# Transformer block with differential and top-k sparse attention and gated FFN

A Trainium2 kernel in Tile, and a series of changes to it. Each change is traced through the code, then its result is given.

The kernel runs one block over 1024 tokens: norm and projections, an indexer whose top-256 scores become `bias`, differential attention (`br` 0), sparse attention (`br` 1), gated mixing and a gated FFN. Most products are computed as float32r high and low halves by `split`, with the passes in `PASS`. Attention walks a list of 96 units; at step `i` each unit runs the stages whose lag matches, so scores, softmax, transposes, value products and stores of different units overlap. Matmuls and transposes write the PSUM tags `mm`, `tr` and `big`, two slots each; the vector and scalar engines drain them and, with GpSimd, work in SBUF, and DMAs carry heads, weights and spills. Order comes from tracked tile accesses and from slots that are freed after a tile's last reader.

## The inputs

The reference program's inputs, by name, type and shape:

~~~text
x: float32 [1, 1024, 1024]
positions: int32 [1, 1024]
norm_mix_g: float32 [1, 1024]
w_in: float32 [1, 1024, 5416]
idx_k_norm_g: float32 [1, 32]
idx_k_norm_b: float32 [1, 32]
diff_lambda_q1: float32 [1, 64]
diff_lambda_k1: float32 [1, 64]
diff_lambda_q2: float32 [1, 64]
diff_lambda_k2: float32 [1, 64]
diff_subln_g: float32 [1, 128]
gate_b: float32 [1, 2048]
w_branch_dsa: float32 [1, 512, 1024]
w_branch_diff: float32 [1, 512, 1024]
w_out: float32 [1, 1024, 1024]
norm_ffn_g: float32 [1, 1024]
w_ffn_in: float32 [1, 1024, 5632]
w_ffn_out: float32 [1, 2816, 1024]
norm_final_g: float32 [1024]
~~~

## The kernel

This version passes the check below.

~~~python
import math
from contextlib import ExitStack
import concourse.bass as bass
import concourse.tile as tile
from concourse import mybir
from concourse._compat import with_exitstack
F32 = mybir.dt.float32
F32R = mybir.dt.float32r
BF = mybir.dt.bfloat16
I32 = mybir.dt.int32
AF = mybir.ActivationFunctionType
OP = mybir.AluOpType
AX = mybir.AxisListType
PSUM = bass.MemoryType.PSUM
DRAM = bass.MemoryType.DRAM
P = 128
S = 1024
D = 1024
NT = S // P
KC = D // P
F = 2816
NF = F // P
N_TOP = 256
DROP = 2
LAM_INIT = 0.8 - 0.6 * math.exp(-0.3 * 0)
EPS = 1e-6
SUB_EPS = 1e-5
BIG = 1e30
FILL = -3.4028235e38
GONE = -3.3e38
FREQ = [1.0, 0.1939227432012558, 0.03760603070259094, 0.007292664609849453,
        0.0014142135623842478, 0.00027424818836152554, 5.3182957344688475e-05,
        1.0313385246263351e-05]
def _pi_parts():
    v, parts = 2.0 * math.pi, []
    for _ in range(4):
        e = math.floor(math.log2(v)) - 7
        p = math.floor(v / 2.0 ** e) * 2.0 ** e
        parts.append(p)
        v -= p
    return parts
@with_exitstack
def block_kernel(ctx, tc, x, pos, g_mix, w_qk, w_v, q_scale, w_idx, w_gate, ikg, ikb, lams, sub_g, gate_b,
                 w_bdsa, w_bdiff, w_out, g_ffn, w_ffi, w_ffo, g_fin, out):
    nc = tc.nc
    V, A, G, T = nc.vector, nc.scalar, nc.gpsimd, nc.tensor
    const = ctx.enter_context(tc.tile_pool(name="const", bufs=1))
    dram = ctx.enter_context(tc.tile_pool(name="scratch", bufs=1, space=DRAM))
    ps = ctx.enter_context(tc.tile_pool(name="ps", bufs=2, space=PSUM))
    small = ctx.enter_context(tc.tile_pool(name="small", bufs=10))
    def mm_bank():
        return ps.tile([P, 512], F32, name="mm")
    def tr_bank():
        return ps.tile([P, 4, P], F32, name="tr")
    def big_bank():
        return ps.tile([P, 2, 512], F32, name="big")
    ident = const.tile([P, P], F32, name="ident")
    caus = const.tile([P, P], F32, name="caus")
    G.memset(caus, 0.0)
    G.memset(ident, 1.0)
    G.affine_select(ident, ident, pattern=[[-1, P]], compare_op=OP.is_equal, fill=0.0, base=0,
                    channel_multiplier=1)
    G.affine_select(caus, caus, pattern=[[-1, P]], compare_op=OP.is_ge, fill=BIG, base=0,
                    channel_multiplier=1)
    def column(src, n, name):
        t = const.tile([P, n], F32, name=name)
        nc.sync.dma_start(t, src)
        return t
    def row(src, n, name, pool=const):
        t = pool.tile([P, n], F32, name=name, bufs=1)
        nc.sync.dma_start(t, bass.AP(tensor=src.tensor, offset=src.offset, ap=[[0, P], [1, n]]))
        return t
    nhalf = const.tile([P, NT], F32, name="nhalf")
    G.memset(nhalf, -0.5)
    def rsqrt(dst, ssq, n, eps):
        k = ssq.shape[-1]
        v = small.tile([P, NT], F32, name="rs_v")
        V.tensor_scalar(v[:, :k], ssq, 1.0 / n, eps, op0=OP.mult, op1=OP.add)
        G.tensor_tensor(dst, v[:, :k], nhalf[:, :k], op=OP.pow)
    def split(hi, lo, src, lo_eng):
        A.activation(hi, src, AF.Copy)
        lo_eng.tensor_sub(lo, src, hi.bitcast(F32))
    qk_hi = [dram.tile([64, 16, S], F32, name=f"qkh{g}") for g in range(2)]
    qk_lo = [dram.tile([64, 16, S], F32, name=f"qkl{g}") for g in range(2)]
    v_dr = dram.tile([NT, P, 512], F32, name="vdr")
    vs_dr = dram.tile([NT, P, 1024], F32, name="vsdr")
    o_dr = [dram.tile([4, P, S], F32, name=f"odr{a}") for a in range(2)]
    gate_dr = [dram.tile([P, S], F32, name=f"gdr{c}") for c in range(16)]
    mb_dr = [dram.tile([P, S], F32, name=f"mbdr{c}") for c in range(KC)]
    PASS = ((0, 0), (1, 0), (0, 1))
    class Weights:
        def __init__(self, pool, raw, n):
            self.pool, self.raw, self.n = pool, raw, n
        def get(self, src, lo_eng=G, raw=None):
            w = src.shape[-1]
            if raw is None:
                raw = self.pool.tile([P, 1024], F32, name="raw", bufs=self.raw)
            nc.sync.dma_start(raw[:, :w], src)
            hi = self.pool.tile([P, 1024], F32R, name="whi", bufs=self.n)
            lo = self.pool.tile([P, 1024], F32R, name="wlo", bufs=self.n)
            split(hi[:, :w], lo[:, :w], raw[:, :w], lo_eng)
            return hi, lo
    def norm(pool, xt, grow, **kw):
        h = pool.tile([P, D], F32, **(kw or {"name": "h"}))
        sq = small.tile([P, 1], F32, name="ssq")
        A.activation(h, xt, AF.Square, accum_out=sq)
        r = small.tile([P, 1], F32, name="rstd")
        rsqrt(r, sq, D, EPS)
        V.scalar_tensor_tensor(h, xt, r, grow, op0=OP.mult, op1=OP.mult)
        return h
    def to_T(h, hi, lo, wide=False):
        if wide:
            pt = big_bank().rearrange("p u (j c) -> p (u j) c", j=4)
            for k in range(KC):
                T.transpose(pt[:, k, :], h[:, k * P:(k + 1) * P], ident)
            split(hi, lo, pt, V)
            return
        for q in range(2):
            pt = tr_bank()
            for j in range(4):
                k = q * 4 + j
                T.transpose(pt[:, j, :], h[:, k * P:(k + 1) * P], ident)
            split(hi[:, q * 4:q * 4 + 4, :], lo[:, q * 4:q * 4 + 4, :], pt, V)
    def halves(i):
        ext = (i + 1) * P
        return (1, ext) if ext <= 512 else (2, ext // 2)
    ph = ExitStack()
    bs = ExitStack()
    bp = bs.enter_context(tc.tile_pool(name="bias", bufs=1, side="right"))
    bias = [bp.tile([P, (i + 1) * P], BF, name=f"bias{i}") for i in range(NT)]
    for i in range(2):
        if i:
            G.memset(bias[i][:, :i * P], 0.0)
        V.tensor_copy(bias[i][:, i * P:], caus)
    hp = ph.enter_context(tc.tile_pool(name="hT", bufs=1))
    hT = [hp.tile([P, KC, S], F32R, name="hT_hi"), hp.tile([P, KC, S], F32R, name="hT_lo")]
    kst_p = ph.enter_context(tc.tile_pool(name="work", bufs=1))
    work = {i: kst_p.tile([P, (i + 1) * P], F32, name=f"score{i}") for i in range(2, NT)}
    wp1 = ph.enter_context(tc.tile_pool(name="w1", bufs=1))
    W = Weights(wp1, 2, 4)
    def rope(eng, pool, xv, tabs, half, **kw):
        x1, x2 = xv[..., 0:half], xv[..., half:2 * half]
        shp = list(x1.shape)
        a = pool.tile([shp[0], 2] + shp[1:], F32, name="rope_a", **kw)
        b = pool.tile([shp[0], 2] + shp[1:], F32, name="rope_b", **kw)
        eng.tensor_mul(a[:, 0], x1, tabs[0])
        eng.tensor_mul(a[:, 1], x2, tabs[1])
        eng.tensor_mul(b[:, 0], x2, tabs[2])
        eng.tensor_mul(b[:, 1], x1, tabs[3])
        eng.tensor_add(x1, a[:, 0], b[:, 0])
        eng.tensor_add(x2, a[:, 1], b[:, 1])
    late = ExitStack()
    ip = late.enter_context(tc.tile_pool(name="idx", bufs=2))
    kst = ip.tile([P, S], F32R, name="kst", bufs=1)
    IX = ip.tile([P, NT, 296], F32, name="ix", bufs=1)
    def idx_proj(t):
        pt = mm_bank()
        n = 0
        for k in range(KC):
            for a, b in PASS:
                T.matmul(pt[:, :296], lhsT=hT[a][:, k, t * P:(t + 1) * P],
                         rhs=wi[k // 2][b][:, (k % 2) * 296:(k % 2) * 296 + 296],
                         start=n == 0, stop=n == 23)
                n += 1
        A.activation(IX[:, t, :], pt[:, :296], AF.Copy)
    def idx_keys(rp):
        kx = IX[:, :, 256:288]
        bc = [P, NT, 32]
        mu = small.tile([P, NT], F32, name="mu")
        V.tensor_reduce(mu, kx, axis=AX.X, op=OP.add)
        V.tensor_scalar(mu, mu, 1.0 / 32, None, op0=OP.mult)
        V.tensor_sub(kx, kx, mu[:, :, None].to_broadcast(bc))
        kj = sp.tile([P, 512], F32, name="xx", bufs=4)[:, :256].rearrange("p (t d) -> p t d", t=NT)
        V.tensor_mul(kj, kx, kx)
        kvar = small.tile([P, NT], F32, name="kvar")
        V.tensor_reduce(kvar, kj, axis=AX.X, op=OP.add)
        kr = small.tile([P, NT], F32, name="krs")
        rsqrt(kr, kvar, 32, EPS)
        V.tensor_mul(kx, kx, kr[:, :, None].to_broadcast(bc))
        V.tensor_mul(kx, kx, kg[:, None, :].to_broadcast(bc))
        V.tensor_add(kx, kx, kb[:, None, :].to_broadcast(bc))
        tabs = [tb[:, :, j:j + 1, :].to_broadcast([P, NT, 9, 4]) for tb in (csI, snI) for j in range(2)]
        rope(V, rp, IX[:, :, 0:288].rearrange("p t (m d) -> p t m d", d=32), tabs, 4)
        V.tensor_scalar(IX[:, :, 288:296], IX[:, :, 288:296], 1.0 / 16, None, op0=OP.mult)
        V.tensor_scalar(IX[:, DROP, 288:296], IX[:, DROP, 288:296], -1.0, None, op0=OP.mult)
    def idx_kT(g):
        k4 = ip.tile([P, 4, 4, 32], F32, name="q4", bufs=1)
        A.activation(k4, IX[:, 4 * g:4 * g + 4, None, 256:288].to_broadcast([P, 4, 4, 32]), AF.Copy)
        tr = tr_bank()
        for j in range(4):
            T.transpose(tr[:, j, :], k4[:, j].rearrange("p a b -> p (a b)"), ident)
        ksl = kst[:, g * 512:(g + 1) * 512]
        tf = tr.rearrange("p a b -> p (a b)")
        A.activation(ksl, tf, AF.Copy)
        for q0 in (32, 96):
            V.tensor_sub(ksl[q0:q0 + 32], tf[q0:q0 + 32], ksl[q0:q0 + 32].bitcast(F32))
    ready = {"t": 1}
    def idx_q(t, g, qst):
        q4 = ip.tile([P, 4, 4, 32], F32, name="q4", bufs=1)
        A.activation(q4, IX[:, t, g * P:(g + 1) * P].rearrange("p (h d) -> p h d", h=4)
                     [:, :, None, :].to_broadcast([P, 4, 4, 32]), AF.Copy)
        tr = tr_bank()
        for j in range(4):
            T.transpose(tr[:, j, :], q4[:, j].rearrange("p a b -> p (a b)"), ident)
        A.activation(qst[:, 4 * g:4 * g + 4, :], tr, AF.Copy)
        V.tensor_sub(qst[64:128, 4 * g:4 * g + 4, :], tr[64:128],
                     qst[64:128, 4 * g:4 * g + 4, :].bitcast(F32))
    def logits_gen():
        nq = None
        for t in range(2, NT):
            ext = (t + 1) * P
            ix = IX[:, t, :]
            if nq is None:
                nq = ip.tile([P, 8, P], F32R, name="qst")
                idx_q(t, 0, nq)
                idx_q(t, 1, nq)
            qst = nq
            nh, w = halves(t)
            for h in range(8):
                lg = big_bank()
                for u in range(nh):
                    T.matmul(lg[:, u, :w], lhsT=qst[:, h, :], rhs=kst[:, u * w:(u + 1) * w],
                             start=True, stop=True)
                rl = ip.tile([P, S], F32, name="rl")
                rv = rl[:, :ext]
                A.activation(rv.rearrange("p (u w) -> p u w", u=nh), lg[:, :nh, :w], AF.Relu)
                if t == DROP:
                    rv = rv[:, ::-1]
                wh = ix[:, 288 + h:289 + h]
                if h == 0:
                    V.tensor_scalar(work[t], rv, wh, None, op0=OP.mult)
                else:
                    V.scalar_tensor_tensor(work[t], rv, wh, work[t], op0=OP.mult, op1=OP.add)
                if h in (3, 5) and t + 1 < NT:
                    if h == 3:
                        nq = ip.tile([P, 8, P], F32R, name="qst")
                    idx_q(t + 1, (h - 3) // 2, nq)
                if h == 7 and t == DROP:
                    G.affine_select(work[t][:, :P], work[t][:, :P], pattern=[[1, P]],
                                    compare_op=OP.is_ge, fill=-FILL, base=1 - P, channel_multiplier=1)
                    ready["t"] = t
                elif h == 7:
                    G.affine_select(work[t][:, t * P:], work[t][:, t * P:], pattern=[[-1, P]],
                                    compare_op=OP.is_ge, fill=FILL, base=0, channel_multiplier=1)
                    ready["t"] = t
                yield ext * 1.3e-3 + 0.06
    def topk_gen():
        for t in range(2, NT):
            while ready["t"] < t:
                yield None
            ext = (t + 1) * P
            for _ in range((ext - N_TOP if t == DROP else N_TOP) // 8):
                m8 = small.tile([P, 8], F32, name="m8")
                tc.keep_in_program_order(V.max(m8, work[t]))
                V.match_replace(work[t], m8, work[t], GONE)
                yield ext * 2.2e-3 + 0.3
            if t == DROP:
                V.tensor_scalar(bias[t], work[t][:, ::-1], GONE, BIG, op0=OP.is_equal, op1=OP.mult)
            else:
                V.tensor_scalar(bias[t], work[t], GONE, BIG, op0=OP.not_equal, op1=OP.mult)
            yield ext * 1.2e-3
    lg_it, tk_it = logits_gen(), topk_gen()
    debt = {"us": 0.0}
    def pump(us, lg):
        debt["us"] += us
        for _ in range(lg):
            c = next(lg_it, None)
            if c is None:
                break
            debt["us"] -= c
        while debt["us"] > 0:
            c = next(tk_it, None)
            if c is None:
                debt["us"] = 0.0
                break
            debt["us"] -= c
    with tc.tile_pool(name="xin", bufs=2) as xp:
        xts = {}
        def load_x(i):
            xts[i] = xp.tile([P, D], F32, name="xt")
            nc.sync.dma_start(xts[i], x[i * P:(i + 1) * P, :])
        load_x(0)
        grow = row(g_mix, D, "grow", xp)
        load_x(1)
        hs = {0: norm(xp, xts[0], grow)}
        wi = [W.get(w_idx[j], V if j % 2 else G) for j in range(4)]
        for i in range(NT + 1):
            if i + 2 < NT:
                load_x(i + 2)
            if i + 1 < NT:
                hs[i + 1] = norm(xp, xts[i + 1], grow)
            if i < NT:
                to_T(hs.pop(i), hT[0][:, :, i * P:(i + 1) * P], hT[1][:, :, i * P:(i + 1) * P], True)
            if 0 <= i - 1 < NT:
                idx_proj(i - 1)
        posi = const.tile([P, NT], I32, name="posi")
        nc.sync.dma_start(posi, pos)
        gb = column(gate_b, 16, "gb")
        sg = column(sub_g, 1, "sg")
        V.tensor_scalar(sg, sg, 1.0 - LAM_INIT, None, op0=OP.mult)
        qs = column(q_scale, 1, "qs")
        kg = row(ikg, 32, "kg")
        kb = row(ikb, 32, "kb")
    posf = const.tile([P, NT], F32, name="posf")
    V.tensor_copy(posf, posi)
    sp = late.enter_context(tc.tile_pool(name="stage", bufs=2))
    tabT = [sp.tile([P, S], F32, name=f"tab{j}", bufs=1) for j in range(2)]
    csI = const.tile([P, NT, 2, 4], F32, name="csI")
    snI = const.tile([P, NT, 2, 4], F32, name="snI")
    MAGIC = 1.5 * 2.0 ** 23
    with tc.tile_pool(name="rope", bufs=1, side="right") as rp:
        ang = rp.tile([P, NT, 8], F32, name="ang")
        kk = rp.tile([P, NT, 8], F32, name="kk")
        kh = rp.tile([P, NT, 8], F32, name="kh")
        sn = rp.tile([P, NT, 8], F32, name="sn")
        cs = rp.tile([P, NT, 8], F32, name="cs")
        for f in range(8):
            V.tensor_scalar(ang[:, :, f], posf, FREQ[f], None, op0=OP.mult)
        V.tensor_scalar(kk, ang, 1.0 / (2.0 * math.pi), None, op0=OP.mult)
        V.tensor_scalar(kk, kk, MAGIC, None, op0=OP.add)
        V.tensor_scalar(kk, kk, -MAGIC, None, op0=OP.add)
        V.tensor_scalar(kh, kk, 4096.0 * MAGIC, None, op0=OP.add)
        V.tensor_scalar(kh, kh, -4096.0 * MAGIC, None, op0=OP.add)
        V.tensor_sub(kk, kk, kh)
        for c in _pi_parts():
            V.scalar_tensor_tensor(ang, kh, -c, ang, op0=OP.mult, op1=OP.add)
            V.scalar_tensor_tensor(ang, kk, -c, ang, op0=OP.mult, op1=OP.add)
        V.tensor_scalar(ang, ang, 3.1415925, -3.1415925, op0=OP.min, op1=OP.max)
        A.activation(sn, ang, AF.Sin)
        A.activation(cs, ang, AF.Abs)
        V.tensor_scalar(cs, cs, -1.0, math.pi / 2, op0=OP.mult, op1=OP.add)
        A.activation(cs, cs, AF.Sin)
        for j in range(2):
            V.tensor_copy(csI[:, :, j, :], cs[:, :, 0:8:2])
            V.tensor_scalar(snI[:, :, j, :], sn[:, :, 0:8:2], 2.0 * j - 1.0, None, op0=OP.mult)
        for j, src in enumerate((cs, sn)):
            for g in range(2):
                wide = sp.tile([P, 512], F32, name="xx", bufs=4).rearrange("p (t a b) -> p t a b", t=4, a=8)
                V.tensor_copy(wide, src[:, 4 * g:4 * g + 4, :, None].to_broadcast([P, 4, 8, 16]))
                tr = tr_bank()
                for i in range(4):
                    T.transpose(tr[:, i, :], wide[:, i].rearrange("p a b -> p (a b)"), ident)
                A.activation(tabT[j][:, g * 512:(g + 1) * 512], tr.rearrange("p a b -> p (a b)"), AF.Copy)
        idx_keys(rp)
    nlam = const.tile([P, 1], F32, name="nlam")
    lamx = sp.tile([P, 512], F32, name="xx", bufs=4)
    lam_t = lamx[:, :256]
    nc.sync.dma_start(lam_t, bass.AP(tensor=lams.tensor, offset=lams.offset, ap=[[0, P], [1, 256]]))
    lsc = lamx[:, 256:384].rearrange("p (a b) -> p a b", a=2)
    lsm = const.tile([P, 2], F32, name="lsm")
    lv = lam_t.rearrange("p (a b c) -> p a b c", a=2, b=2)
    V.tensor_mul(lsc, lv[:, :, 0, :], lv[:, :, 1, :])
    V.tensor_reduce(lsm, lsc, axis=AX.X, op=OP.add)
    A.activation(lsm, lsm, AF.Exp)
    V.tensor_sub(nlam, lsm[:, 1:2], lsm[:, 0:1])
    V.tensor_scalar(nlam, nlam, -LAM_INIT, None, op0=OP.add)
    srcs = []
    for br in range(2):
        srcs += [w_qk[br, c] for c in range(8)]
    srcs += [w_v[g, j] for g in range(4) for j in range(2)] + [w_gate[c] for c in range(16)]
    wt = {}
    def fetch(n):
        if n < len(srcs) and n not in wt:
            wt[n] = W.get(srcs[n])
    def chunk_mm(dst, w, u):
        n = 0
        for k in range(KC):
            for a, b in PASS:
                T.matmul(dst, lhsT=w[b][:, k * P:(k + 1) * P], rhs=hT[a][:, k, u * 512:(u + 1) * 512],
                         start=n == 0, stop=n == 23)
                n += 1
    def store(br, c, u, hi, lo):
        for t, dr in ((hi, qk_hi), (lo, qk_lo)):
            nc.sync.dma_start(dr[br].rearrange("d m s -> (d m) s")[c * P:(c + 1) * P, u * 512:(u + 1) * 512],
                              t.bitcast(F32))
    def st_tiles():
        return sp.tile([P, 512], F32R, name="st_hi", bufs=3), sp.tile([P, 512], F32R, name="st_lo", bufs=3)
    fetch(0)
    fetch(1)
    extra = [lambda: idx_kT(0), lambda: idx_kT(1)]
    def fill(us):
        if extra:
            extra.pop(0)()
        else:
            pump(us, 2)
    roped = []
    def flush():
        while roped:
            b_, u_, outs = roped.pop()
            for c_, o in enumerate(outs):
                hi, lo = st_tiles()
                split(hi, lo, o, V)
                store(b_, c_, u_, hi, lo)
    for br in range(2):
        w0 = 8 * br
        for u in range(2):
            fetch(w0 + 2 + u)
            xx = []
            for c in range(2):
                pt = mm_bank()
                chunk_mm(pt, wt[w0 + c], u)
                xx.append(sp.tile([P, 512], F32, name="xx", bufs=4))
                A.activation(xx[c], pt, AF.Copy, scale=qs[:, 0:1])
                if c:
                    flush()
                fill(5.2)
            ct, st = (tb[:, u * 512:(u + 1) * 512] for tb in tabT)
            ra = sp.tile([P, 512], F32, name="ra", bufs=1)
            rb = sp.tile([P, 512], F32, name="rb", bufs=1)
            G.tensor_mul(ra, xx[0], ct)
            G.tensor_mul(rb, xx[1], st)
            G.tensor_sub(ra, ra, rb)
            G.tensor_mul(xx[1], xx[1], ct)
            G.tensor_mul(xx[0], xx[0], st)
            G.tensor_add(xx[1], xx[1], xx[0])
            roped.append((br, u, (ra, xx[1])))
        for c in range(2, 8):
            fetch(w0 + c + 2)
            for u in range(2):
                pt = mm_bank()
                chunk_mm(pt, wt[w0 + c], u)
                hi, lo = st_tiles()
                A.activation(hi, pt, AF.Copy, scale=qs[:, 0:1])
                V.scalar_tensor_tensor(lo, pt, qs[:, 0:1], hi.bitcast(F32), op0=OP.mult, op1=OP.subtract)
                store(br, c, u, hi, lo)
                if u:
                    flush()
                fill(5.2)
    for g in range(4):
        w0 = 16 + 2 * g
        for s in range(4):
            if s % 2 == 0:
                fetch(w0 + 2 + s // 2)
            pt = mm_bank().rearrange("p (a b) -> p a b", a=2)
            for tt in range(2):
                t = 2 * s + tt
                n = 0
                for k in range(KC):
                    for a, b in PASS:
                        T.matmul(pt[:, tt, :], lhsT=hT[a][:, k, t * P:(t + 1) * P],
                                 rhs=wt[w0 + k // 4][b][:, (k % 4) * 256:(k % 4) * 256 + 256],
                                 start=n == 0, stop=n == 23)
                        n += 1
            xe = sp.tile([P, 512], F32, name="xx", bufs=4).rearrange("p (a b) -> p a b", a=2)
            A.activation(xe, pt, AF.Copy)
            if g < 2:
                nc.sync.dma_start(v_dr[2 * s:2 * s + 2].rearrange("c p d -> p c d")
                                  [:, :, g * 256:(g + 1) * 256], xe)
            else:
                for tt, xs in enumerate(st_tiles()):
                    src = xe[:, tt, :].rearrange("p (j s d) -> p j s d", j=2, s=2)
                    xv = xs.rearrange("p (j s d) -> p j s d", j=2, s=4)
                    A.activation(xv[:, :, 0:4:3, :], src, AF.Copy)
                    G.tensor_sub(xv[:, :, 1:3, :], src, xv[:, :, 0:4:3, :].bitcast(F32))
                    nc.sync.dma_start(vs_dr[2 * s + tt][:, (g - 2) * 512:(g - 1) * 512], xs.bitcast(F32))
            fill(5.3)
    pump(0.0, 100)
    late.close()
    stk = bs.enter_context(tc.tile_pool(name="stk", bufs=4, side="right"))
    gst = bs.enter_context(tc.tile_pool(name="gst", bufs=2, side="right"))
    causw = stk.tile([P, S], BF, name="causw", bufs=1)
    G.memset(causw[:, :S - P], 0.0)
    V.tensor_copy(causw[:, S - P:], caus)
    def load_maps(br, h):
        for m in range(2):
            q = stk.tile([P, S], F32R, name="qs")
            kh_ = stk.tile([P, S], F32R, name="khs")
            kl_ = stk.tile([P, S], F32R, name="kls")
            for j in range(2):
                rows = slice(j * 64, j * 64 + 64)
                nc.sync.dma_start(q[rows].bitcast(F32), (qk_hi if j == m else qk_lo)[br][:, 2 * h + m, :])
                nc.sync.dma_start(kh_[rows].bitcast(F32), qk_hi[br][:, 8 + 2 * h + m, :])
                nc.sync.dma_start(kl_[rows].bitcast(F32), qk_lo[br][:, 8 + 2 * h + m, :])
            maps[br, 2 * h + m] = q, kh_, kl_
    def load_v(br, n):
        if (br, n) in vals or n >= (8 if br else 4):
            return
        vals[br, n] = v = stk.tile([P, NT, P], F32R if br else F32, name="vt", bufs=3)
        nc.sync.dma_start(v.bitcast(F32), (vs_dr if br else v_dr).rearrange("c p d -> p c d")[:, :, n * P:(n + 1) * P])
    maps, vals = {}, {}
    def load_head(br, h):
        if (br, 2 * h) in maps or h >= 4:
            return
        load_maps(br, h)
        load_v(br, 2 * h if br else h)
    load_head(0, 0)
    for c in range(16):
        fetch(24 + c + 2)
        gt = big_bank()
        for u in range(2):
            chunk_mm(gt[:, u, :], wt[24 + c], u)
        ge = gst.tile([P, S], F32, name="gt")
        A.activation(ge, gt.rearrange("p a b -> p (a b)"), AF.Sigmoid, bias=gb[:, c:c + 1])
        nc.sync.dma_start(gate_dr[c], ge)
        if c == 15:
            A.activation(small.tile([P, 1], F32, name="warm"), ge[:, 0:1], AF.Exp)
        pump(10.2, 0)
    pump(1000.0, 0)
    ph.close()
    at = ExitStack()
    W2 = Weights(at.enter_context(tc.tile_pool(name="w2", bufs=1)), 0, 4)
    op_ = at.enter_context(tc.tile_pool(name="oT", bufs=1))
    oT = [op_.tile([P, 4, S], F32R, name="oT_hi"), op_.tile([P, 4, S], F32R, name="oT_lo")]
    at1 = ExitStack()
    ap_ = at1.enter_context(tc.tile_pool(name="att", bufs=2))
    EVERY, PARKED = 3, 3
    ORDER = (7, 6, 5, 4, 3, 2, 1, 0)
    ORDER2 = (7, 6, 2, 3, 5, 4, 0, 1)
    def scores(mp, t):
        q, kh_, kl_ = mp
        nh, w = halves(t)
        n = max(w, 256)
        sp_ = big_bank()
        for u in range(nh):
            cols = slice(u * w, u * w + n)
            T.matmul(sp_[:, u, :n], lhsT=q[:, t * P:(t + 1) * P], rhs=kh_[:, cols], start=True, stop=False)
            T.matmul(sp_[:, u, :n], lhsT=q[:, t * P:(t + 1) * P], rhs=kl_[:, cols], start=False, stop=True)
        return sp_[:, :nh, :w], nh
    def transposed(pm, t):
        at_ = ap_.tile([P, 2, S], F32, name="wide", bufs=4)[:, 0, :].rearrange("p (a b) -> p a b", a=NT)
        for c0 in range(0, t + 1, 4):
            n = min(4, t + 1 - c0)
            tr = tr_bank()
            for c in range(n):
                T.transpose(tr[:, c, :], pm[:, (c0 + c) * P:(c0 + c + 1) * P], ident)
            A.activation(at_[:, c0:c0 + n, :], tr[:, :n, :], AF.Copy)
        return at_
    def pv(at_, t, v):
        o = mm_bank()
        for c in range(t + 1):
            T.matmul(o[:, :P], lhsT=at_[:, c, :], rhs=v[:, c, :], start=c == 0, stop=c == t)
        return o
    def finish_T(o_rows, chunk, scale):
        for half in range(2):
            tr = tr_bank()
            for j in range(4):
                T.transpose(tr[:, j, :], o_rows[:, half * 4 + j, :], ident)
            tf = tr.rearrange("p a b -> p (a b)")
            hi, lo = (o[:, chunk, half * 512:half * 512 + 512] for o in oT)
            if scale is None:
                split(hi, lo, tf, V)
            else:
                A.activation(hi, tf, AF.Copy, scale=scale)
                V.scalar_tensor_tensor(lo, tf, scale, hi.bitcast(F32), op0=OP.mult, op1=OP.subtract)
    def branch(wb, c):
        bt = big_bank()
        n = 0
        for k in range(4):
            for a, b in PASS:
                for u in range(2):
                    T.matmul(bt[:, u, :], lhsT=wb[k][b][:, c * P:(c + 1) * P],
                             rhs=oT[a][:, k, u * 512:(u + 1) * 512], start=n == 0, stop=n == 11)
                n += 1
        return bt.rearrange("p a b -> p (a b)")
    class Unit:
        pass
    rows_of = {}
    def rows_tile(key):
        if key not in rows_of:
            rows_of[key] = gst.tile([P, S], F32, name="gt").rearrange("p (a b) -> p a b", a=NT)
        return rows_of[key]
    def diff_Q(u, m):
        sv, nh = scores(maps[0, 2 * u.h + m], u.t)
        pm = ap_.tile([P, 2, S], F32, name="wide", bufs=4)[:, 0, :] if m else ap_.tile([P, S], F32, name="pm", bufs=5)
        mx = small.tile([P, 1], F32, name="mx")
        V.tensor_tensor_reduce(pm[:, :u.ext].rearrange("p (u w) -> p u w", u=nh), sv,
                               causw[:, S - u.ext:].rearrange("p (u w) -> p u w", u=nh), 1.0,
                               -FILL, OP.add, OP.min, accum_out=mx)
        sm = small.tile([P, 1], F32, name="sm")
        A.activation(pm[:, :u.ext], pm[:, :u.ext], AF.Exp, bias=mx, scale=-1.0, accum_out=sm)
        u.pm.append(pm)
        u.sm.append(sm)
    def diff_A0(u):
        u.pm, u.sm = [], []
        diff_Q(u, 0)
    def diff_A1(u):
        diff_Q(u, 1)
    def diff_X(u):
        u.rc = small.tile([P, 1], F32, name="rc")
        V.reciprocal(u.rc, u.sm[0])
        cf = small.tile([P, 1], F32, name="cf")
        V.reciprocal(cf, u.sm[1])
        V.scalar_tensor_tensor(cf, u.sm[0], nlam, cf, op0=OP.mult, op1=OP.mult)
        p0, p1 = u.pm[0][:, :u.ext], u.pm[1][:, :u.ext]
        V.scalar_tensor_tensor(p0, p1, cf, p0, op0=OP.mult, op1=OP.add)
    def diff_B(u):
        u.pT = transposed(u.pm[0], u.t)
    def diff_C(u):
        o = pv(u.pT, u.t, vals[0, u.h])
        ob = rows_tile((0, u.h))
        A.activation(ob[:, u.t, :], o[:, :P], AF.Copy, scale=u.rc)
        if u.last:
            jk = ap_.tile([P, 2, S], F32, name="wide", bufs=4)[:, 0, :].rearrange("p (a b) -> p a b", a=NT)
            G.tensor_mul(jk, ob, ob)
            ssq = small.tile([P, NT], F32, name="ssq8")
            V.tensor_reduce(ssq, jk, axis=AX.X, op=OP.add)
            rs = small.tile([P, NT], F32, name="rs8")
            rsqrt(rs, ssq, P, SUB_EPS)
            G.tensor_mul(ob, ob, rs[:, :, None].to_broadcast([P, NT, P]))
    def diff_D(u):
        if u.last:
            finish_T(rows_of.pop((0, u.h)), u.h, sg[:, 0:1])
            if u.h == 2:
                u.wb.extend(W2.get(w_bdiff[k], raw=gst.tile([P, S], F32, name="gt")) for k in range(4))
    def dsa_A(u):
        sv, nh = scores(maps[1, u.m], u.t)
        u.pm = ap_.tile([P, S], F32, name="pm", bufs=5)
        msv = u.pm[:, :u.ext].rearrange("p (u w) -> p u w", u=nh)
        mx = small.tile([P, 1], F32, name="mx")
        V.tensor_tensor_reduce(msv, sv, bias[u.t].rearrange("p (u w) -> p u w", u=nh), 1.0,
                               -FILL, OP.add, OP.min, accum_out=mx)
        u.sm = small.tile([P, 1], F32, name="sm")
        A.activation(u.pm[:, :u.ext], u.pm[:, :u.ext], AF.Exp, bias=mx, scale=-1.0, accum_out=u.sm)
    def dsa_X(u):
        rc = small.tile([P, 1], F32, name="rc")
        V.reciprocal(rc, u.sm)
        if u.t < 4:
            A.activation(u.pm[:, :u.ext], u.pm[:, :u.ext], AF.Copy, scale=rc)
        else:
            V.tensor_scalar(u.pm[:, :u.ext], u.pm[:, :u.ext], rc, None, op0=OP.mult)
    def dsa_B(u):
        pr = u.pr
        if not hasattr(pr, "pT"):
            pr.pT = [ap_.tile([P, NT, 2, P], F32R, name="wide", bufs=4) for _ in range(2)]
            for part in pr.pT:
                G.memset(part[:, u.t | 1, 0, :].bitcast(F32), 0.0)
        j = u.t % 2
        for c0 in range(0, u.t + 1, 4):
            n = min(4, u.t + 1 - c0)
            tr = tr_bank()
            for c in range(n):
                T.transpose(tr[:, c, :], u.pm[:, (c0 + c) * P:(c0 + c + 1) * P], ident)
            split(pr.pT[0][:, c0:c0 + n, j, :], pr.pT[1][:, c0:c0 + n, j, :], tr[:, :n, :], V)
    def dsa_C(u):
        pr = u.pr
        pr.n += 1
        if pr.n < 2:
            return
        o = mm_bank()
        v = vals[1, u.m]
        top = u.t | 1
        for c in range(top + 1):
            for a in range(2):
                T.matmul(o[:, :256], lhsT=v[:, c, :], rhs=pr.pT[a][:, c].rearrange("p j t -> p (j t)"),
                         start=c == 0 and a == 0, stop=c == top and a == 1)
        r = u.m % 2 * 64
        own, oth = slice(r, r + 64), slice(64 - r, 128 - r)
        aux = ap_.tile([P, 256], F32, name="aux")
        A.activation(aux[own], o[oth, :256], AF.Copy)
        cols = slice(u.t // 2 * 256, u.t // 2 * 256 + 256)
        if u.h < PARKED:
            hi, lo = (ap_.tile([P, 256], F32R, name=f"so{a}")[own] for a in range(2))
        else:
            hi, lo = (x_[own, u.h, cols] for x_ in oT)
        V.tensor_add(aux[own], o[own, :256], aux[own])
        split(hi, lo, aux[own], G)
        if u.h < PARKED:
            for dr, x_ in zip(o_dr, (hi, lo)):
                nc.sync.dma_start(dr[u.h, own, cols], x_.bitcast(F32))
    def dsa_D(u):
        if u.chunk is not None:
            c, hf = u.chunk // 2, u.chunk % 2
            if hf == 0:
                u.fill.gt = gst.tile([P, S], F32, name="gt")
                nc.sync.dma_start(u.fill.gt, gate_dr[8 + c])
            gt = u.fill.gt[:, hf * 512:hf * 512 + 512]
            bt = mm_bank()
            n = 0
            for k in range(4):
                for a, b in PASS:
                    T.matmul(bt, lhsT=u.wb[k][b][:, c * P:(c + 1) * P],
                             rhs=oT[a][:, k, hf * 512:(hf + 1) * 512], start=n == 0, stop=n == 11)
                    n += 1
            V.tensor_mul(gt, bt, gt)
            nc.sync.dma_start(mb_dr[c][:, hf * 512:hf * 512 + 512], gt)
        if u.last and u.m == 2 * PARKED - 1:
            for h in range(PARKED):
                for dr, x_ in zip(o_dr, oT):
                    nc.sync.dma_start(x_[:, h, :].bitcast(F32), dr[h])
            wa.extend(W2.get(w_bdsa[k], raw=gst.tile([P, S], F32, name="gt")) for k in range(4))
    units, wbd, wa = [], [], []
    for h in range(4):
        for j, t in enumerate(ORDER):
            u = Unit()
            u.br, u.h, u.t, u.ext, u.first, u.last = 0, h, t, (t + 1) * P, j == 0, j == NT - 1
            u.wb = wbd
            u.f = ((1, diff_X), (0, diff_A0), (3, diff_B), (0, diff_A1), (4, diff_C), (7, diff_D))
            units.append(u)
    fill_ = Unit()
    for m in range(8):
        prs = {}
        for j, t in enumerate(ORDER2):
            u = Unit()
            u.pr = prs.setdefault(t // 2, Unit())
            u.pr.n = 0
            u.br, u.m, u.h, u.t, u.ext, u.first, u.last = 1, m, m // 2, t, (t + 1) * P, j == 0, j == NT - 1
            u.wb = wbd
            n = 8 * m + j
            u.fill = fill_
            u.chunk = n // EVERY if n % EVERY == 0 and n // EVERY < 2 * KC else None
            u.f = ((0, dsa_A), (1, dsa_X), (2, dsa_B), (4, dsa_C), (7, dsa_D))
            units.append(u)
    for i in range(len(units) + 9):
        if i < len(units) and units[i].first:
            u = units[i]
            load_head(u.br, u.h)
            if u.br:
                load_v(1, u.m + 1)
            if u.br == 0 or u.m % 2 == 0:
                load_head(*((u.br, u.h + 1) if u.h < 3 or u.br else (1, 0)))
        todo = []
        for lag in range(10):
            if 0 <= i - lag < len(units):
                u = units[i - lag]
                todo += [(j, f, u) for j, (l, f) in enumerate(u.f) if l == lag]
        for _, f, u in sorted(todo, key=lambda z: z[0]):
            f(u)
    at1.close()
    bs.close()
    acp = ctx.enter_context(tc.tile_pool(name="actAB", bufs=1, side="right"))
    actA = [acp.tile([P, KC, 512], F32R, name=f"actA{a}") for a in range(2)]
    actB = [acp.tile([P, KC, 512], F32R, name=f"actB{a}") for a in range(2)]
    wo_s = ctx.enter_context(ExitStack())
    W3 = Weights(wo_s.enter_context(tc.tile_pool(name="wo", bufs=1, side="right")), 2, 4)
    with tc.tile_pool(name="mw", bufs=2) as mw:
        wot = {}
        def fetch_o(n):
            if n < 8 and n not in wot:
                wot[n] = W3.get(w_out[n // 2, n % 2])
        def load_gate(c):
            gt = mw.tile([P, S], F32, name="gt")
            mb = mw.tile([P, S], F32, name="mb")
            nc.sync.dma_start(gt, gate_dr[c])
            nc.sync.dma_start(mb, mb_dr[c])
            return gt, mb
        gts = {0: load_gate(0)}
        for c in range(KC):
            if c + 1 < KC:
                gts[c + 1] = load_gate(c + 1)
            gt, mb = gts.pop(c)
            bt = branch(wa, c)
            V.tensor_mul(gt, bt, gt)
            V.tensor_add(gt, gt, mb)
            for half, act in enumerate((actA, actB)):
                split(act[0][:, c, :], act[1][:, c, :], gt[:, half * 512:half * 512 + 512], V)
            if c >= 4:
                fetch_o(c - 4)
    at.close()
    fx = ctx.enter_context(tc.tile_pool(name="fx", bufs=1))
    x2 = [fx.tile([P, D], F32, name=f"x2_{i}") for i in range(NT)]
    actC = [fx.tile([P, KC, 512], F32R, name=f"actC{a}") for a in range(2)]
    for i in range(NT):
        nc.sync.dma_start(x2[i], x[i * P:(i + 1) * P, :])
    wgu = {}
    def fetch_g(n):
        if n < 2 * NF and n not in wgu:
            wgu[n] = W3.get(w_ffi[n // 2 + (n % 2) * NF], V if n == 3 else G)
    with tc.tile_pool(name="h2in", bufs=2) as xp:
        grow = row(g_ffn, D, "grow", xp)
        hq = {}
        def h2_T(i):
            act = actC if i < 4 else actA
            sl = slice(i % 4 * P, i % 4 * P + P)
            to_T(hq.pop(i), act[0][:, :, sl], act[1][:, :, sl], i < 6)
        for q in range(4):
            for i in range(NT):
                act = actA if i < 4 else actB
                pt = mm_bank()
                n = 0
                for k in range(KC):
                    for a, b in PASS:
                        T.matmul(pt[:, :256], lhsT=act[a][:, k, i % 4 * P:i % 4 * P + P],
                                 rhs=wot[2 * q + k // 4][b][:, (k % 4) * 256:(k % 4) * 256 + 256],
                                 start=n == 0, stop=n == 23)
                        n += 1
                sl = slice(q * 256, q * 256 + 256)
                V.tensor_add(x2[i][:, sl], pt[:, :256], x2[i][:, sl])
                if q == 3:
                    hq[i] = norm(xp, x2[i], grow, name="h", bufs=3)
                    if i >= 2:
                        h2_T(i - 2)
                    if i in (1, 3):
                        fetch_g(i // 2)
                elif i in (2, 5):
                    fetch_o(2 * q + 2 + (i == 5))
        for i in range(NT - 2, NT):
            h2_T(i)
    h2 = (actC, actA)
    with tc.tile_pool(name="wf", bufs=1) as wf, tc.tile_pool(name="fa", bufs=2) as fa:
        WF = Weights(wf, 2, 2)
        def slot(f):
            return [b.rearrange("p (s a) c -> p s (a c)", a=2)[:, f % 3, :] for b in actB]
        def ffn_out(items, i, u):
            pt = (mm_bank if u else tr_bank)()
            pt = pt if u else pt.rearrange("p a b -> p (a b)")
            n = 0
            for f, w in items:
                a_ = slot(f)
                for a, b in PASS:
                    T.matmul(pt, lhsT=a_[a][:, i * P:(i + 1) * P], rhs=w[b][:, u * 512:(u + 1) * 512],
                             start=n == 0, stop=n == 3 * len(items) - 1)
                    n += 1
            sl = slice(u * 512, u * 512 + 512)
            V.tensor_add(x2[i][:, sl], pt, x2[i][:, sl])
        done = []
        for f in range(NF):
            fetch_g(2 * f + 2)
            fetch_g(2 * f + 3)
            wg_, wu = wgu.pop(2 * f), wgu.pop(2 * f + 1)
            todo = [(i, u) for i in range(NT) for u in range(2)] if done and f < NF - 1 else []
            sa = slot(f)
            for u in range(2):
                gu = big_bank()
                for j, w in enumerate((wg_, wu)):
                    n = 0
                    for k in range(KC):
                        for a, b in PASS:
                            T.matmul(gu[:, j, :], lhsT=w[b][:, k * P:(k + 1) * P],
                                     rhs=h2[u][a][:, k, :], start=n == 0, stop=n == 23)
                            n += 1
                    if j == 0:
                        si = fa.tile([P, 512], F32, name="si")
                        A.activation(si, gu[:, 0, :], AF.Silu)
                    for _ in range(4):
                        if todo:
                            ffn_out(done, *todo.pop(0))
                sl = slice(u * 512, u * 512 + 512)
                V.tensor_mul(si, gu[:, 1, :], si)
                split(sa[0][:, sl], sa[1][:, sl], si, V)
            if f < NF - 1:
                done = []
            done.append((f, WF.get(w_ffo[f])))
        grow = wf.tile([P, D], F32, name="raw", bufs=2)
        nc.sync.dma_start(grow, bass.AP(tensor=g_fin.tensor, offset=g_fin.offset, ap=[[0, P], [1, D]]))
        for i in range(NT):
            sq = small.tile([P, 2], F32, name="ssq2")
            for u in range(2):
                sl = slice(u * 512, u * 512 + 512)
                ffn_out(done, i, u)
                si = fa.tile([P, 512], F32, name="si")
                A.activation(si, x2[i][:, sl], AF.Square, accum_out=sq[:, u:u + 1])
            V.tensor_add(sq[:, 0:1], sq[:, 0:1], sq[:, 1:2])
            r = small.tile([P, 1], F32, name="rstd")
            rsqrt(r, sq[:, 0:1], D, EPS)
            for u in range(2):
                sl = slice(u * 512, u * 512 + 512)
                V.scalar_tensor_tensor(x2[i][:, sl], x2[i][:, sl], r, grow[:, sl], op0=OP.mult, op1=OP.mult)
                nc.sync.dma_start(out[i * P:(i + 1) * P, sl], x2[i][:, sl])
def _layout(i):
    import numpy as np
    def f(n):
        return np.asarray(i[n])
    def cols(v):
        return np.ascontiguousarray(np.asarray(v).reshape(-1, P).T)
    def moving(w, n, m):
        c = w.shape[1] // n
        return np.ascontiguousarray(
            w.reshape(-1, m, P, c, n).transpose(3, 0, 2, 1, 4).reshape(c, -1, P, m * n))
    def station(w):
        c = w.shape[1] // P
        return np.ascontiguousarray(
            w.reshape(-1, P, c, P).transpose(2, 1, 0, 3).reshape(c, P, -1))
    w = f("w_in")[0]
    a = {}
    a["x"] = np.ascontiguousarray(f("x")[0])
    a["pos"] = cols(f("positions")[0])
    a["g_mix"] = np.ascontiguousarray(f("norm_mix_g")[0])
    qk = []
    for lo in (1832, 0):
        qk.append(station(np.ascontiguousarray(
            w[:, lo:lo + 1024].reshape(D, 16, 64).transpose(0, 2, 1)).reshape(D, 1024)))
    a["w_qk"] = np.stack(qk)
    a["w_v"] = moving(np.concatenate([w[:, 2856:3368], w[:, 1024:1536]], axis=1), 256, 4)
    a["q_scale"] = np.tile(np.repeat(np.float32([-0.125, 1.0]), 8), 8).reshape(P, 1)
    a["w_idx"] = moving(w[:, 1536:1832], 296, 2)[0]
    a["w_gate"] = station(w[:, 3368:])
    a["ikg"] = np.ascontiguousarray(f("idx_k_norm_g")[0])
    a["ikb"] = np.ascontiguousarray(f("idx_k_norm_b")[0])
    a["lams"] = np.concatenate([f(f"diff_lambda_{n}")[0] for n in ("q1", "k1", "q2", "k2")])
    a["sub_g"] = cols(f("diff_subln_g")[0])
    a["gate_b"] = cols(f("gate_b")[0])
    a["w_bdsa"] = np.ascontiguousarray(f("w_branch_dsa")[0].reshape(4, P, D))
    a["w_bdiff"] = np.ascontiguousarray(f("w_branch_diff")[0].reshape(4, P, D))
    a["w_out"] = moving(f("w_out")[0], 256, 4)
    a["g_ffn"] = np.ascontiguousarray(f("norm_ffn_g")[0])
    a["w_ffi"] = station(f("w_ffn_in")[0])
    a["w_ffo"] = np.ascontiguousarray(f("w_ffn_out")[0].reshape(NF, P, D))
    a["g_fin"] = np.ascontiguousarray(f("norm_final_g"))
    return a
_ORDER = ["x", "pos", "g_mix", "w_qk", "w_v", "q_scale", "w_idx", "w_gate", "ikg", "ikb", "lams", "sub_g", "gate_b",
          "w_bdsa", "w_bdiff", "w_out", "g_ffn", "w_ffi", "w_ffo", "g_fin"]
def kernel(**inputs):
    import concourse.bacc as _bacc
    from concourse.bass_utils import run_bass_kernel_spmd as _run
    nc = _bacc.Bacc("TRN2", target_bir_lowering=False, num_devices=1)
    lay = _layout(inputs)
    arrays, args = {}, []
    for name in _ORDER:
        v = lay[name]
        arrays[f"in_{name}_dram"] = v
        args.append(nc.dram_tensor(f"in_{name}_dram", v.shape, mybir.dt.from_np(v.dtype),
                                   kind="ExternalInput").ap())
    args.append(nc.dram_tensor("out_0_dram", (S, D), F32, kind="ExternalOutput").ap())
    with tile.TileContext(nc) as tc:
        block_kernel(tc, *args)
    r = _run(nc, [arrays], core_ids=[0])
    return r.results[0]["out_0_dram"].reshape(1, S, D)
~~~

## The check

Each version is built for the chip and then run in the instruction-level simulator with its race detector on. The run must end, and the outputs must be finite and agree with the reference within bounds. A version can fail by a data race (a PSUM bank conflict among them), a semaphore race, a deadlock, NaN or inf, wrong values, a read of memory that it has not written, or a refusal by the build. The simulator fills memory that was never written with NaN and refuses most reads of bytes that still belong to an earlier tile. Tile gives a tile its slot at its first write; tiles of one tag take their slots in the order in which the code first writes them, while other ready work may be reordered; a deadlock over slots is found when the kernel is built.

## Change 1, to the kernel above

~~~diff
--- before.py
+++ after.py
@@ -462,16 +462,17 @@
     G.memset(causw[:, :S - P], 0.0)
     V.tensor_copy(causw[:, S - P:], caus)
     def load_maps(br, h):
+        kl_ = stk.tile([P, S], F32R, name="kls", bufs=2)
         for m in range(2):
             q = stk.tile([P, S], F32R, name="qs")
             kh_ = stk.tile([P, S], F32R, name="khs")
-            kl_ = stk.tile([P, S], F32R, name="kls")
             for j in range(2):
                 rows = slice(j * 64, j * 64 + 64)
                 nc.sync.dma_start(q[rows].bitcast(F32), (qk_hi if j == m else qk_lo)[br][:, 2 * h + m, :])
                 nc.sync.dma_start(kh_[rows].bitcast(F32), qk_hi[br][:, 8 + 2 * h + m, :])
-                nc.sync.dma_start(kl_[rows].bitcast(F32), qk_lo[br][:, 8 + 2 * h + m, :])
-            maps[br, 2 * h + m] = q, kh_, kl_
+            own = slice(m * 64, m * 64 + 64)
+            nc.sync.dma_start(kl_[own].bitcast(F32), qk_lo[br][:, 8 + 2 * h + m, :])
+            maps[br, 2 * h + m] = q, kh_, kl_, own
     def load_v(br, n):
         if (br, n) in vals or n >= (8 if br else 4):
             return
@@ -498,7 +499,7 @@
     pump(1000.0, 0)
     ph.close()
     at = ExitStack()
-    W2 = Weights(at.enter_context(tc.tile_pool(name="w2", bufs=1)), 0, 4)
+    W2 = Weights(at.enter_context(tc.tile_pool(name="w2", bufs=1)), 1, 4)
     op_ = at.enter_context(tc.tile_pool(name="oT", bufs=1))
     oT = [op_.tile([P, 4, S], F32R, name="oT_hi"), op_.tile([P, 4, S], F32R, name="oT_lo")]
     at1 = ExitStack()
@@ -507,7 +508,7 @@
     ORDER = (7, 6, 5, 4, 3, 2, 1, 0)
     ORDER2 = (7, 6, 2, 3, 5, 4, 0, 1)
     def scores(mp, t):
-        q, kh_, kl_ = mp
+        q, kh_, kl_, own = mp
         nh, w = halves(t)
         n = max(w, 256)
         sp_ = big_bank()
@@ -561,13 +562,14 @@
         return rows_of[key]
     def diff_Q(u, m):
         sv, nh = scores(maps[0, 2 * u.h + m], u.t)
-        pm = ap_.tile([P, 2, S], F32, name="wide", bufs=4)[:, 0, :] if m else ap_.tile([P, S], F32, name="pm", bufs=5)
+        ms = ap_.tile([P, S], F32, name="ms", bufs=3)
         mx = small.tile([P, 1], F32, name="mx")
-        V.tensor_tensor_reduce(pm[:, :u.ext].rearrange("p (u w) -> p u w", u=nh), sv,
+        V.tensor_tensor_reduce(ms[:, :u.ext].rearrange("p (u w) -> p u w", u=nh), sv,
                                causw[:, S - u.ext:].rearrange("p (u w) -> p u w", u=nh), 1.0,
                                -FILL, OP.add, OP.min, accum_out=mx)
+        pm = ap_.tile([P, 2, S], F32, name="wide", bufs=4)[:, 0, :] if m else ap_.tile([P, S], F32, name="pm0", bufs=3)
         sm = small.tile([P, 1], F32, name="sm")
-        A.activation(pm[:, :u.ext], pm[:, :u.ext], AF.Exp, bias=mx, scale=-1.0, accum_out=sm)
+        A.activation(pm[:, :u.ext], ms[:, :u.ext], AF.Exp, bias=mx, scale=-1.0, accum_out=sm)
         u.pm.append(pm)
         u.sm.append(sm)
     def diff_A0(u):
@@ -601,16 +603,17 @@
         if u.last:
             finish_T(rows_of.pop((0, u.h)), u.h, sg[:, 0:1])
             if u.h == 2:
-                u.wb.extend(W2.get(w_bdiff[k], raw=gst.tile([P, S], F32, name="gt")) for k in range(4))
+                u.wb.extend(W2.get(w_bdiff[k]) for k in range(4))
     def dsa_A(u):
         sv, nh = scores(maps[1, u.m], u.t)
-        u.pm = ap_.tile([P, S], F32, name="pm", bufs=5)
-        msv = u.pm[:, :u.ext].rearrange("p (u w) -> p u w", u=nh)
+        ms = ap_.tile([P, S], F32, name="ms", bufs=3)
+        msv = ms[:, :u.ext].rearrange("p (u w) -> p u w", u=nh)
         mx = small.tile([P, 1], F32, name="mx")
         V.tensor_tensor_reduce(msv, sv, bias[u.t].rearrange("p (u w) -> p u w", u=nh), 1.0,
                                -FILL, OP.add, OP.min, accum_out=mx)
+        u.pm = ap_.tile([P, S], F32, name="pm0", bufs=3)
         u.sm = small.tile([P, 1], F32, name="sm")
-        A.activation(u.pm[:, :u.ext], u.pm[:, :u.ext], AF.Exp, bias=mx, scale=-1.0, accum_out=u.sm)
+        A.activation(u.pm[:, :u.ext], ms[:, :u.ext], AF.Exp, bias=mx, scale=-1.0, accum_out=u.sm)
     def dsa_X(u):
         rc = small.tile([P, 1], F32, name="rc")
         V.reciprocal(rc, u.sm)
@@ -677,7 +680,7 @@
             for h in range(PARKED):
                 for dr, x_ in zip(o_dr, oT):
                     nc.sync.dma_start(x_[:, h, :].bitcast(F32), dr[h])
-            wa.extend(W2.get(w_bdsa[k], raw=gst.tile([P, S], F32, name="gt")) for k in range(4))
+            wa.extend(W2.get(w_bdsa[k], raw=None if k % 2 else gst.tile([P, S], F32, name="gt")) for k in range(4))
     units, wbd, wa = [], [], []
     for h in range(4):
         for j, t in enumerate(ORDER):
~~~

The low key halves of both maps of a head now share one `kls` tile, masked scores go to a new `ms` tag with `pm0` written by the exponential, and `W2` gets a raw slot. Two things are to be checked: whether the full-height `kl_` matmul in `scores` adds only negligible terms from rows outside `own`, and whether `ms`, `pm0`, `wide` and `raw` slots free in first-write order within SBUF.

Rows `m*64` to `m*64+63` of `q` take `qk_hi`, the other 64 take `qk_lo`. The DMAs of m = 0 and m = 1 write rows 0–63 and 64–127 of the one `kl_`, so all 128 rows are written, and the reads in `scores` wait for both. Inside `own` the matmul adds high query times low key. Outside it adds low query times the other map's low key, a product of two rounding residues, the order that `PASS` already omits in the projections.

An `ms` tile is freed by its own Exp. `pm0` of unit i takes the slot of unit i−3, freed by transposes in `diff_B` (lag 3) or `dsa_B` (lag 2) that need nothing from unit i. `wide` peaks at four: two transposed tiles, a map-1 tile and `jk`, or two `pT` pairs. Each load through the one `raw` slot frees it by its `split`.

Per partition `kls` loses 8 KiB, `raw` adds 4, and `ms` with `pm0` take 24 where `pm` took 20. The sum is unchanged.

Verdict: it passes the check.

Result: the version passed the check.

## Change 2, to the kernel above

~~~diff
--- before.py
+++ after.py
@@ -462,6 +462,7 @@
     G.memset(causw[:, :S - P], 0.0)
     V.tensor_copy(causw[:, S - P:], caus)
     def load_maps(br, h):
+        kl_ = stk.tile([P, S], F32R, name="kls", bufs=2)
         for m in range(2):
             q = stk.tile([P, S], F32R, name="qs")
             kh_ = stk.tile([P, S], F32R, name="khs")
~~~

An extra `kls` tile with `bufs=2` is requested at the top of `load_maps`, before the loop that requests its own `kls` tile for each map. Two things are to be checked: whether the tag `kls` keeps enough slots for the maps of the current and the prefetched head, and whether the tile requested before the loop needs no slot, write or release.

The pool `stk` is opened with `bufs=4`, so `kl_ = stk.tile([P, S], F32R, name="kls")` in the loop asks for 4 slots. Each head writes two of these tiles, one per map, and `load_head` fetches the next head while the current one is read: four live tiles, four slots. The new line asks under the same name with `bufs=2`. A tile's tag is its name, and all tiles of one tag in a pool share one set of slots.

The tile from the new line has no writer. The loop binds `kl_` anew before the first DMA into it, so the earlier tile takes no slot and needs no release. Its request still sets the tag's count to 2.

On `load_head(0, 0)`, with `m` at 0, the loop's request asks for 4 under that tag. One tag cannot have two counts, and the build stops at that line. The rule is the allocator's; the unwritten tile would touch no byte on a chip.

Verdict: the build refuses it.

Result: the version was refused by the build.

~~~text
AssertionError: In a pool, same tags must have the same bufs, align_bytes and offset, but bufs 4 != 2 or align_bytes 32 != 32 or offset None != None for kls
  line 906, in kernel: block_kernel(tc, *args)
  line 487, in block_kernel: load_head(0, 0)
  line 485, in load_head: load_maps(br, h)
  line 469, in load_maps: kl_ = stk.tile([P, S], F32R, name="kls")
~~~

## Change 3, on top of change 1

~~~diff
--- before.py
+++ after.py
@@ -515,7 +515,7 @@
         for u in range(nh):
             cols = slice(u * w, u * w + n)
             T.matmul(sp_[:, u, :n], lhsT=q[:, t * P:(t + 1) * P], rhs=kh_[:, cols], start=True, stop=False)
-            T.matmul(sp_[:, u, :n], lhsT=q[:, t * P:(t + 1) * P], rhs=kl_[:, cols], start=False, stop=True)
+            T.matmul(sp_[:, u, :n], lhsT=q[own, t * P:(t + 1) * P], rhs=kl_[own, cols], start=False, stop=True)
         return sp_[:, :nh, :w], nh
     def transposed(pm, t):
         at_ = ap_.tile([P, 2, S], F32, name="wide", bufs=4)[:, 0, :].rearrange("p (a b) -> p a b", a=NT)
~~~

The second matmul in `scores` now contracts only the 64 partitions in `own` of `q` and `kl_` instead of all 128. Two things are to be checked: whether rows `own` of `q` and of `kl_` hold the high query and low key halves of the same map, and whether a 64-row matmul starting at partition 0 or 64 accumulates correctly onto the 128-row product in `sp_`.

In `load_maps`, `(qk_hi if j == m else qk_lo)` puts map `m`'s high query half in rows `m*64` to `m*64+63` of `q`, the rows that `own` names. The DMA into `kl_[own]` reads `qk_lo[br][:, 8 + 2 * h + m, :]`, the low key half of the same map. So the 64-row product is high query times low key, added to the 128-row product of both query halves with the high key. Only low times low is absent, the term `PASS` also omits.

Both operands start at partition 0 or both at 64. The Trainium skill, page "TensorE: Matmul & The Clock Gate", permits row starts at 0, 32, 64 and 96 and has matmuls complete in program order. The output keeps 128 partitions and `n` ≤ 512 columns: the matmul with `start=True` writes them all, the one with `start=False` adds to them. The two values of `u` lie in separate 2 KiB banks of `big`, so neither start disturbs the other's sum.

Verdict: it passes the check.

Result: the version passed the check.
